# A change to a kernel

A Trainium2 kernel in raw Bass. Each change is traced through the code before it is run; then its result is given, and at the end why.

## The inputs

From the reference program:

~~~python
D_MODEL = 2048
BATCH = 1
SEQ = 2048
DEPTH = 1
CHUNK = 64
MEM_TOKENS = 256
MIX_WIDTH = D_MODEL
A_HEAD_DIM = 64
A_WIDTH = MIX_WIDTH // 2
A_HEADS = A_WIDTH // A_HEAD_DIM
A_KV_HEADS = max(1, A_HEADS // 8)
A_GROUP = A_HEADS // A_KV_HEADS
A_KV_WIDTH = A_KV_HEADS * A_HEAD_DIM
WINDOW = 128
WINDOW_CHUNKS = WINDOW // CHUNK
A_KEYS = WINDOW_CHUNKS * CHUNK
CONV_WIDTH = MIX_WIDTH // 4
CONV_TAPS = 3
MEM_HEADS = 4
MEM_WIDTH = MIX_WIDTH - A_WIDTH - CONV_WIDTH
MEM_HEAD_DIM = MEM_WIDTH // MEM_HEADS
N_BUCKETS = 32
MAX_DISTANCE = WINDOW
EPS = 1e-6
SPLIT_SIZES = (A_WIDTH, A_KV_WIDTH, A_KV_WIDTH, A_WIDTH,
               CONV_WIDTH, CONV_WIDTH, CONV_WIDTH, CONV_WIDTH,
               MEM_WIDTH, MEM_WIDTH)
IN_WIDTH = sum(SPLIT_SIZES)
kernel_name = "hymba_style_swa_sink_shortconv_memxattn_layer"
_drawn_inputs = setup_inputs
def setup_inputs(seed: int = 0) -> dict:
    key = jax.random.key(seed)
    ks = jax.random.split(key, 16)
    f32 = jnp.float32
    x = jax.random.normal(ks[0], (BATCH, SEQ, D_MODEL), f32)
    mem = jax.random.normal(ks[1], (BATCH, MEM_TOKENS, D_MODEL), f32)
    ln_gain = 1.0 + 0.02 * jax.random.normal(ks[2], (DEPTH, D_MODEL), f32)
    w_in = jax.random.normal(ks[3], (DEPTH, D_MODEL, IN_WIDTH), f32) * D_MODEL ** -0.5
    q_norm_a = 1.0 + 0.02 * jax.random.normal(ks[4], (DEPTH, A_HEAD_DIM), f32)
    k_norm_a = 1.0 + 0.02 * jax.random.normal(ks[5], (DEPTH, A_HEAD_DIM), f32)
    sinks = 0.5 * jax.random.normal(ks[6], (DEPTH, A_HEADS), f32)
    conv_w = jax.random.normal(ks[7], (DEPTH, CONV_TAPS, CONV_WIDTH), f32) * CONV_TAPS ** -0.5
    mem_ln_gain = 1.0 + 0.02 * jax.random.normal(ks[8], (DEPTH, D_MODEL), f32)
    w_mem_kv = jax.random.normal(ks[9], (DEPTH, D_MODEL, 2 * MEM_WIDTH), f32) * D_MODEL ** -0.5
    q_norm_m = 1.0 + 0.02 * jax.random.normal(ks[10], (DEPTH, MEM_HEAD_DIM), f32)
    k_norm_m = 1.0 + 0.02 * jax.random.normal(ks[11], (DEPTH, MEM_HEAD_DIM), f32)
    w_out = jax.random.normal(ks[12], (DEPTH, MIX_WIDTH, D_MODEL), f32) * MIX_WIDTH ** -0.5
    rel_bias = 0.5 * jax.random.normal(ks[13], (N_BUCKETS, A_HEADS), f32)
    return {"x": x, "mem": mem, "ln_gain": ln_gain, "w_in": w_in,
            "q_norm_a": q_norm_a, "k_norm_a": k_norm_a, "sinks": sinks, "conv_w": conv_w,
            "mem_ln_gain": mem_ln_gain, "w_mem_kv": w_mem_kv, "q_norm_m": q_norm_m,
            "k_norm_m": k_norm_m, "w_out": w_out, "rel_bias": rel_bias}
def setup_inputs(seed=0):
    import zlib
    import numpy as np
    out = dict(_drawn_inputs(seed))
    spreads = {}
    factors = {'ln_gain': 4.698,
     'q_norm_a': 57.51,
     'k_norm_a': 49.679,
     'sinks': 8.0,
     'mem_ln_gain': 41.3,
     'q_norm_m': 40.006,
     'k_norm_m': 40.375,
     'rel_bias': 8.0}
    for name, (base, spread) in spreads.items():
        noise = np.random.default_rng([zlib.crc32(name.encode()), seed]).standard_normal(out[name].shape)
        drawn = base * np.exp(spread * noise) if base else spread * noise
        out[name] = __import__('jax').numpy.asarray(drawn.astype(out[name].dtype))
    for name, factor in factors.items():
        out[name] = (out[name] * factor).astype(out[name].dtype)
    return out
~~~

## The kernel

This version passes the check below. Parts that the changes do not touch are left out, as marked.

~~~python
import itertools
import math
from contextlib import ExitStack
import numpy as np
import concourse.bass as bass
from concourse import mybir
F32 = mybir.dt.float32
F32R = mybir.dt.float32r
ALU = mybir.AluOpType
ACT = mybir.ActivationFunctionType
AX = mybir.AxisListType
P = 128
# ... lines 13 to 23 left out
GROUPS = SEQ // TOK
KT = D // P
TT = TOK // P
# ... lines 27 to 34 left out
GROUP_SLOTS = KV_SLOTS + SB_SLOTS * (len(BLOCKS) - 1)
MEM_SLOTS = 2 * SB_SLOTS
OUT_BASE = MEM_SLOTS + GROUPS * GROUP_SLOTS
# ... lines 38 to 62 left out
SCORES_AT = {s: u for u, s in enumerate(UNIT_SLOTS)}
# ... lines 64 to 72 left out
for _j, _b in enumerate(BLOCKS):
# ... lines 74 to 98 left out
            ("S4", "B22"))
T_ROW = {"T1": 0, "T3": 1, "T4": 2, "T2": 3}
OPENS = (0, 1, 4)
HALF_K = KT // 2
PRODUCT_SLOTS = 4
PAIR_SLOTS = len(PRODUCTS) * PRODUCT_SLOTS
PAIRS = 8
GATE_COLUMNS = ((G_A, G_A + 512), (G_C, G_M))
# ... lines 107 to 115 stand in the diff
STAGE_LOADS = 3
LAST_SILU_AT = 1
LAST_MIX_AT = {0: ("c21", 2, 4), 6: ("c12", 0, 2), 7: ("c12", 2, 4)}
MIXED_COUNT = {"c11": 0, "c22": 4, "c21": 8, "c12": 12}
X_LOAD_AT = {1: 0, 4: 1, 7: 2, 10: 3}
X_SQUARE_AT = {3: 0, 6: 1, 9: 2, 12: 3}
X_RSQRT_AT = {4: 0, 7: 1, 10: 2}
X_RSQRT_LATE_AT = {13: 3}
# ... lines 124 to 155 left out
def program(nc, x, mem, ln_gain, w_in, q_norm_a, k_norm_a, sinks, conv_w, mem_ln_gain, w_mem_kv,
# ... lines 157 to 161 left out
    with ctx:
# ... lines 163 to 186 left out
        w_hi, w_lo = w_both[:, 0], w_both[:, 1]
# ... lines 188 to 199 left out
        u2 = nc.alloc_sbuf_tensor_at("u2", [P, TT, 512], F32, offset=vals_at)
# ... lines 201 to 263 left out
        half_used = sem("half_used")
        dense_done = sem("dense_done")
# ... lines 266 to 336 left out
        a_lo_ready = sem("a_lo_ready")
        p1_kept = sem("p1_kept")
        sums_read = sem("sums_read")
        stage_in = sem("stage_in")
        stage_half_in = [sem(f"stage_half_in{n}") for n in range(2)]
        resid_added = sem("resid_added")
        stored = {c: sem(f"stored_{c}") for c in ("c11", "c12", "c21", "c22")}
# ... lines 344 to 347 left out
        def first_low_stands(eng, count):
            eng.wait_ge(lo_ready, lows_of(count) + 1)
        def second_low_stands(eng, count):
            if count in DVE_LOWS:
                eng.wait_ge(dve_low, DVE_LOWS.index(count) + 1)
            else:
                eng.wait_ge(lo_ready, lows_of(count) + 2)
        def product_stands(eng, r, i, t):
            n = r * len(PRODUCTS) + i
            if t < 3:
                eng.wait_ge(dense_done, OUT_DONE + 3 * n + t + 1)
            else:
                eng.wait_ge(half_used, 2 * (OUT_BASE + PRODUCT_SLOTS * (n + 1)))
        def product_banks(r, i):
            one, other = (ps_s, ps_t, ps_z, ps_o), acc
            first = (one, other) if r % 2 == 0 else (other, one)
            return first[i % 2]
# ... lines 365 to 368 left out
        def x_row(rows, k):
            return rows.rearrange("p (x k a) -> p k x a", k=4, a=32)[:, k % 4]
# ... lines 371 to 389 left out
        def a_parts(j, h):
            at = 2 * (j % 2) + h
            if j < 2:
                return a_hi_0[:, at, :], a_lo_0[:, at, :]
            return a_hi[:, at, :], a_lo[:, at, :]
        def buffer_free(eng, r, block):
            if r == 0:
                return
            if gating(r - 1):
                eng.wait_ge(mixed, 16 * nth_pair(r - 1) + MIXED_COUNT[block] + 4)
            else:
                eng.wait_ge(stored[block], 16 * nth_pair(r - 1) + 16)
        def reads_of(r):
            return sum(READS_A_PAIR - 4 * gating(n) for n in range(r))
# ... lines 404 to 414 left out
        def out_block(r, token_half, column_half):
            row, col = (r // 4) * 1024 + 512 * token_half, (r % 2) * 1024 + 512 * column_half
            return slice(row, row + 512), slice(col, col + 512)
        def sums_stand(eng, done, b, slots):
            if b < 3:
                eng.wait_ge(dense_done, done + b + 1)
            else:
                eng.wait_ge(half_used, 2 * slots)
# ... lines 423 to 426 left out
        def q_blocks(kind):
            return slice(12, 16) if kind == 2 else slice(4 * kind, 4 * kind + 4)
        def flat(rows, kind):
            return rows[:, q_blocks(kind), :].rearrange("p b t -> p (b t)")
        def mem_query(i, head):
            return flat(early, 2).rearrange("p (i h x) -> p i h x", i=4, h=M_HEADS)[:, i, head, :]
        def a_query(a, c, p):
            rows = slice(64 * (p // 2), 64 * (p // 2) + 64)
            return flat(early, a).rearrange("p (i t x) -> p i t x", i=4, t=TT)[
                rows, 2 * (c % 2) + p % 2, c // 2, :]
        def h_buffer(kq):
            return xt[:, :] if kq == 1 else tiles4(early, (0, None, 1, 3)[kq])
        def h_fetch(eng, group, kq, to, landed):
            eng.dma_start(to.rearrange("p (x y) -> p x y", y=4 * 32),
                          h_rows[group, :, :, P * kq:P * kq + P].rearrange("x p y -> p x y")
                          ).then_inc(landed, 16)
        def regions_scored(eng, g, kq):
            if kq == 0:
                eng.wait_ge(scored, g * UNITS + 8)
            elif kq == 1:
                eng.wait_ge(scored, g * UNITS + LAST_LOCAL + 1)
            elif kq == 2:
                eng.wait_ge(conv_step, (g + 1) * CONV_STEPS)
            else:
                eng.wait_ge(scored, g * UNITS + UNITS)
        def h_load(eng, g, kq):
            eng.wait_ge(h_stored, 16 * TT * (g + 1))
            if kq == 1:
                eng.wait_ge(x_flipped, (g + 1) * TT + 1)
            else:
                regions_scored(eng, g, (0, None, 1, 3)[kq])
            h_fetch(eng, g + 1, kq, h_buffer(kq), h_in[kq])
        def top_load(eng, kq):
            eng.wait_ge(h_stored, 16 * TT * GROUPS)
            regions_scored(eng, GROUPS - 1, kq)
            h_fetch(eng, 0, kq, tiles4(x_top, kq), top_in[kq])
        def low_load(eng, kq):
            eng.wait_ge(half_used, 2 * OUT_BASE - 16 + 4 * kq + 4)
            h_fetch(eng, 1, kq, tiles4(x_low, kq), low_in[kq])
# ... lines 466 to 473 left out
        def rows_in(src, tile):
            return src[P * tile:P * tile + P, :].rearrange("p (k c) -> p k c", c=P)
        def first_rows(tile):
            if tile < 2:
                return (xt if tile == 0 else stage[:, :, :].rearrange("p a b -> p (a b)"))[:, :] \
                    .rearrange("p (k c) -> p k c", c=P)
            half = (ungated, early)[(tile - 2) // 2]
            return tiles4(half, 2 + (tile - 2) % 2).rearrange("p (k c) -> p k c", c=P)
        def mem_load(eng, part, tile):
# ... lines 483 to 488 stand in the diff
                if not first:
                    second_low_stands(sp, count - 4)
                    first_low_stands(sp, count - 4)
                sp.dma_start(raw[:, slot_mod, :].rearrange("p (j c) -> p j c", c=src.shape[1]),
                             src.rearrange("(j p) c -> p j c", p=P)).then_inc(raw_in[slot_mod], 16)
            def move_probs(g, u):
                sp.wait_ge(turned, g * UNITS + u + 3)
                if g or u >= 2:
                    sp.wait_ge(valued, g * UNITS + u)
                for i in range(4):
                    sp.dma_start(probs_t[:, u % 2, i, :], blocks_t[32 * i:32 * i + 32, u % 2, :, :]
                                 ).then_inc(moved[u % 2], 16)
            def store_queries(g, kind):
                sp.wait_ge(q_turned, g * 3 + kind + 1)
                sp.wait_ge(q_in[kind], 16 * g)
                sp.dma_start(q_rows[kind].rearrange("i (c j) x -> (i c) (j x)", j=4),
                             flat(ungated, kind)).then_inc(q_out[kind], 16)
            def load_queries(g, kind):
                sp.wait_ge(q_out[kind], 16 * (g + 1))
                sp.dma_start(flat(early, kind).rearrange("p (i x) -> p i x", i=4),
                             q_rows[kind].rearrange("i p x -> p i x")).then_inc(q_in[kind], 16)
            def last_load(pos):
                what, kq = LAST_LOAD_POS[pos]
                (top_load if what == "top" else low_load)(sp, kq)
            def bias_store():
                sp.wait_ge(bias_sb, 1)
                sp.dma_start(bias_rows[:, :, 0:REL],
                             bias_out_rows.unsqueeze(1).broadcast_to([16, CHUNK, REL])
                             ).then_inc(bias_out, 16)
            def bias_load():
                sp.wait_ge(bias_out, 16)
                for n, e in itertools.product(range(4), range(2)):
                    sp.dma_start(
# ... lines 522 to 526 left out
            def vec(row, n, src):
                sp.dma_start(vec_rows[row:row + n, :], src).then_inc(vecs_in, 16)
            sp.dma_start(vec_rows[MEM_GAIN:MEM_GAIN + KT, :],
                         mem_ln_gain[0].rearrange("(k p) -> k p", p=P)).then_inc(mem_gain_in, 16)
            weights(0, 0, True, w_mem_kv[0:256, 0:512])
            for tile in range(2):
                mem_load(sp, 1, tile)
            weights(1, 1, True, w_mem_kv[256:512, 0:512])
            for tile in range(2):
                mem_load(sp, 2, tile)
# ... lines 537 to 539 left out
            for i, src in enumerate((q_norm_a, k_norm_a)):
                sp.dma_start(vec_rows[NORMS + i:NORMS + i + 1, :].rearrange("o (h d) -> o h d", h=2),
# ... lines 542 to 544 left out
            sp.dma_start(probs_t[0:BUCKETS, 0, :, :].rearrange("p a b -> p (a b)")[:, 0:REL],
                         one_hot).then_inc(c_dma, 16)
            sp.dma_start(rel_tab[:, :], rel_bias).then_inc(c_dma, 16)
            sp.dma_start(sink[:, :], sinks).then_inc(c_dma, 16)
            sp.dma_start(gain_of[:, :], gain_rows).then_inc(c_dma, 16)
# ... lines 550 to 552 left out
            for g in range(GROUPS):
                base = g * GROUP_SLOTS + MEM_SLOTS
                at = 0
                for name in BLOCKS:
                    c0 = COLUMN[name]
                    if name == "KV":
                        for s in range(KV_SLOTS):
                            if GROUP_SLOTS * g + s in MOVE_POS:
                                move_probs(*MOVE_POS[GROUP_SLOTS * g + s])
                            if g and s in H_LOAD_POS:
                                h_load(sp, g - 1, H_LOAD_POS[s])
# ... lines 564 to 582 left out
            sp.wait_ge(t_stored, 16 * SB_SLOTS * GROUPS)
            for j in range(OUT_SLOTS):
# ... lines 585 to 589 left out
                    row, half = 1024 * (name[1] == "2") + 256 * s, name[2] == "2"
                    if gating(r):
                        col = GATE_COLUMNS[r % 2][half]
                        src = w_in[row:row + 256, col:col + 512]
                    else:
                        col = 1024 * (r % 2) + 512 * half
                        src = w_out[row:row + 256, col:col + 512]
                if GROUP_SLOTS * GROUPS + j in MOVE_POS:
                    move_probs(*MOVE_POS[GROUP_SLOTS * GROUPS + j])
# ... lines 599 to 604 stand in the diff
            nc.gpsimd.memset(minus_half[:, :], -0.5).then_inc(c_pool, 1)
            pool.wait_ge(c_pool, 2)
            nc.gpsimd.affine_select(out=ident[:, :], in_=ident[:, :], compare_op=ALU.not_equal,
                                    fill=1.0, base=0, pattern=[[-1, P]],
                                    channel_multiplier=1).then_inc(c_pool, 1)
            pool.wait_ge(c_pool, 3)
            def low(slot_mod, count):
                for half in range(1 if count in DVE_LOWS else 2):
                    at = 2 * (slot_mod % 2) + half
                    pool.wait_ge(hi_ready, 2 * count + half + 1)
                    nc.gpsimd.tensor_tensor(w_lo[:, at, :],
                                            raw[:, slot_mod, HALF * half:HALF * half + HALF],
                                            w_hi[:, at, :].bitcast(F32),
# ... lines 618 to 621 left out
            def query_root(g, kind, part):
                cols = slice(16 * part, 16 * part + 16)
                rsqrt(q_scale[:, cols], q_mean[:, cols], 16, q_meaned, g * 3 + kind + 1, q_rstd)
# ... lines 625 to 657 left out
            for g in range(GROUPS):
                base = g * GROUP_SLOTS + MEM_SLOTS
                for s in range(GROUP_SLOTS):
# ... lines 661 to 673 left out
                    for kind, part in RSQRT_AT.get(s, ()):
                        query_root(g, kind, part)
                    if s in T_SUM_AT:
                        t_sum(g, *T_SUM_AT[s])
            def add_resid(r, block, first, made):
                to = {"c22": u3, "c21": p1, "c12": u2}[block]
                if block == "c21":
                    pool.wait_ge(stage_half_in[first // 2], 16 * nth_pair(r) + 16)
                else:
                    pool.wait_ge(stage_in, 16 * (STAGE_LOADS * nth_pair(r) + (2 if block == "c22" else 3)))
                for t in (first, first + 1):
                    pool.wait_ge(sums_read, reads_of(r) + made + (t + 1 if block == "c22" else 0))
                    nc.gpsimd.tensor_tensor(to[:, t, :], to[:, t, :], stage[:, t, :],
                                            ALU.add).then_inc(resid_added, 1)
            def mix(r, block, first, end):
                quarter, rows = gated_rows(r, block)
                gates = {"c11": stage, "c22": u3, "c21": p1, "c12": u2}[block]
                if first == 0:
                    pool.wait_ge(half_in[quarter + 4 * (block[1] == "2")], 16 * (r // 4) + 16)
                for t in range(first, end):
                    pool.wait_ge(silu_ready, 16 * nth_pair(r) + MIXED_COUNT[block] + t + 1)
                    to = rows[:, 4 * quarter + t, :]
                    nc.gpsimd.tensor_tensor(to, gates[:, t, :], to, ALU.mult).then_inc(mixed, 1)
            for j in range(OUT_SLOTS):
                if j + 2 < OUT_SLOTS:
                    low((j + 2) % 4, OUT_BASE + j + 2)
                r, at = j // PAIR_SLOTS, j % PAIR_SLOTS
                if gating(r):
                    if at in MIX_AT:
                        mix(r, *MIX_AT[at])
# ... lines 704 to 707 left out
        def _(act):
# ... lines 709 to 714 left out
            def high(slot_mod, count, early_slot=False):
                act.wait_ge(raw_in[slot_mod], (count - slot_mod) * 4 + 16)
                for half in range(2):
                    if not early_slot:
                        act.wait_ge(half_used, 2 * (count - 2) + half + 1)
                    nc.scalar.activation(w_hi[:, 2 * (slot_mod % 2) + half, :],
# ... lines 721 to 734 left out
            def first_square(at):
                tile = FIRST_SQUARE_AT[at]
                if tile < 2:
                    for part in range(len(MEM_PARTS)):
                        act.wait_ge(mem_in[2 * part + tile], 16)
# ... lines 740 to 761 left out
            def x_half_load(n):
                act.wait_ge(a_lo_ready, 2 * 2 * PAIR_SLOTS)
# ... lines 764 to 768 left out
            def half_load(r, n):
                if r < 2:
                    act.wait_ge(half_used, 2 * OUT_BASE)
                    act.wait_ge(rows_stored, 64 * (GROUPS - (n < 4)))
                else:
                    act.wait_ge(a_lo_ready, 2 * 4 * PAIR_SLOTS)
# ... lines 775 to 782 left out
            def mem_high(quad):
                tile, q = quad % 2, quad // 2
                act.wait_ge(x_turned, quad + 1)
                for j in range(4):
                    k = 4 * q + j
                    hi = nc.scalar.activation(mem_rows_hi[:, k, P * tile:P * tile + P],
                                              mem_banks[quad % 4][:, j * P:j * P + P],
                                              ACT.Copy, scale=mem_gain[:, k:k + 1])
                hi.then_inc(x_hi, 1)
            def h_high(g, k):
                act.wait_ge(h_in[k // 4], 16 * g + 16)
                act.wait_ge(half_used, 2 * (MEM_SLOTS + (g + 1) * GROUP_SLOTS - SB_SLOTS) + k + 1)
# ... lines 795 to 837 left out
            def evacuate(j, name, g, slots):
# ... lines 839 to 841 left out
                elif name in TOKEN_BLOCKS:
                    rows = early[:, q_blocks(j - 1), :]
                    if name == "QM":
                        act.wait_ge(h_stored, 16 * TT * (g + 1))
                    for t in range(4):
                        sums_stand(act, done, t, slots)
                        nc.scalar.activation(rows[:, t, :], acc[t][:, :],
# ... lines 849 to 894 left out
            def attention_out(g, u):
# ... lines 896 to 898 left out
                if kind == "M":
                    to = ungated[:, 12 + 2 * c:14 + 2 * c, :].rearrange(
                        "p b (t i q) -> p b t i q", t=TT, i=4)[:, :, :, a, :]
                    nc.scalar.activation(to, ps_o[:, 0:256].rearrange("p (h t q) -> p h t q", h=2, t=TT),
# ... lines 903 to 920 left out
            for s in range(MEM_SLOTS):
                if s == SB_SLOTS - 1:
                    act.wait_ge(x_rstd, MEM_SQUARED)
                    for m in range(2):
                        act.wait_ge(half_used, 2 * SB_SLOTS) if m else act.wait_ge(dense_done, 1)
                        nc.scalar.activation(stage[:, 2 + m, :], acc[m][:, :], ACT.Copy,
                                             scale=mem_scale[:, m:m + 1]).then_inc(bank_free[m], 1)
                if s == MEM_SLOTS - 1:
                    for m in range(2):
                        act.wait_ge(half_used, 2 * MEM_SLOTS) if m else act.wait_ge(dense_done, 2)
# ... lines 931 to 949 left out
            def a_high(j, h):
# ... lines 951 to 968 left out
                if j >= 2:
                    act.wait_ge(half_used, 2 * (OUT_BASE + j - 2) + h + 1)
# ... lines 971 to 974 left out
                nc.scalar.activation(in_32s(a_parts(j, h)[0]), a_source(j, h),
# ... lines 976 to 1023 left out
            def gate_silu(r, block):
                gp = nth_pair(r)
                if block == "c11":
                    if r == 0:
                        act.wait_ge(half_used, 2 * (OUT_BASE + 2))
                    else:
                        act.wait_ge(mixed, 16 * (gp - 1) + 4)
                        act.wait_ge(resid_added, 12 * 2 * (r // 4))
                for t in range(TT):
                    if block == "c11":
                        product_stands(act, r, 2, t)
                        nc.scalar.activation(stage[:, t, :], product_banks(r, 2)[t][:, :],
                                             ACT.Silu).then_inc(silu_ready, 1)
                    else:
                        i = {"c22": 4, "c21": 5, "c12": 6}[block]
                        act.wait_ge(sums_read, reads_of(r) + reads_in(r, i) - 4 + t + 1)
                        to = {"c22": u3, "c21": p1, "c12": u2}[block][:, t, :]
                        nc.scalar.activation(to, to, ACT.Silu).then_inc(silu_ready, 1)
            def rows_of(dram, r, token_half, column_half):
                rows, cols = out_block(r, token_half, column_half)
                return dram[rows, cols].rearrange("(t p) c -> p t c", p=P)
            for j in range(OUT_SLOTS):
                r, at = j // PAIR_SLOTS, j % PAIR_SLOTS
                n = nth_pair(r)
                if at == 1 and r and not gating(r - 1):
                    act.wait_ge(sums_read, reads_of(r))
                    act.dma_start(rows_of(out, r - 1, 0, 1), u2[:, :, :]).then_inc(stored["c12"], 16)
                if at == LAST_SILU_AT and r and gating(r - 1):
                    gate_silu(r - 1, "c12")
                if at == PRODUCT_SLOTS:
                    buffer_free(act, r, "c21")
                    for t in range(TT):
                        product_stands(act, r, 0, t)
                        nc.scalar.activation(p1[:, t, :], product_banks(r, 0)[t][:, :],
# ... lines 1058 to 1060 left out
                if j + 2 < OUT_SLOTS:
                    high((j + 2) % 4, OUT_BASE + j + 2)
# ... lines 1063 to 1075 left out
                if at == 2:
                    act.wait_ge(mixed, 32 * (r // 4) + 20)
                    act.wait_ge(resid_added, 12 * n)
                    act.dma_start(stage[:, :, :], rows_of(x, r, 0, 0)).then_inc(stage_in, 16)
                if at == 14:
                    act.wait_ge(sums_read, reads_of(r) + 8)
                    act.dma_start(rows_of(out, r, 0, 0), stage[:, :, :]).then_inc(stored["c11"], 16)
                if at == 16:
                    act.wait_ge(stored["c11"], 16 * n + 16)
                    act.dma_start(stage[:, :, :], rows_of(x, r, 1, 1)).then_inc(stage_in, 16)
                if at in (19, 20):
                    tiles = slice(2 * (at - 19), 2 * (at - 19) + 2)
                    act.wait_ge(resid_added, 12 * n + 2 * (at - 19) + 2)
                    act.dma_start(stage[:, tiles, :], rows_of(x, r, 1, 0)[:, tiles, :]
                                  ).then_inc(stage_half_in[at - 19], 16)
                if at == 23:
                    act.wait_ge(resid_added, 12 * n + 8)
                    act.dma_start(stage[:, :, :], rows_of(x, r, 0, 1)).then_inc(stage_in, 16)
                if at == 21:
                    act.wait_ge(sums_read, reads_of(r) + 16)
                    act.dma_start(rows_of(out, r, 1, 1), u3[:, :, :]).then_inc(stored["c22"], 16)
# ... lines 1097 to 1110 stand in the diff
            nc.vector.memset(keys[:, :, :], 0.0).then_inc(c_dve, 1)
            nc.vector.memset(v_carry[:, :], 0.0).then_inc(c_dve, 1)
            nc.vector.memset(carry[:, :, :], 0.0).then_inc(c_dve, 1)
            nc.vector.memset(prev_mask[:, :], MASKED).then_inc(unmasked, 1)
            dve.wait_ge(c_dve, 3)
            def first_mean(at):
                tile = FIRST_SQUARE_AT[at]
                dve.wait_ge(x_squares, at + 1)
                nc.vector.tensor_scalar(x_mean[:, tile:tile + 1], x_sq[:, tile:tile + 1], 1.0 / D, EPS,
                                        ALU.mult, ALU.add).then_inc(x_meaned, 1)
            def first_scale(at):
                tile = FIRST_SQUARE_AT[at]
                dve.wait_ge(x_rstd, at + 1)
                rows = first_rows(tile)
                nc.vector.tensor_scalar(rows, rows, x_scale[:, tile:tile + 1], None,
# ... lines 1126 to 1154 left out
            def weight_low(count):
                at = 2 * (count % 2) + 1
                dve.wait_ge(hi_ready, 2 * count + 2)
                nc.vector.tensor_tensor(w_lo[:, at, :], raw[:, count % 4, HALF:],
                                        w_hi[:, at, :].bitcast(F32), ALU.subtract).then_inc(dve_low, 1)
            def x_mean_of(g, n):
                dve.wait_ge(x_squares, 2 + TT + g * TT + n + 1)
                nc.vector.tensor_scalar(x_mean[:, 0:1], x_sq[:, 0:1], 1.0 / D, EPS,
                                        ALU.mult, ALU.add).then_inc(x_meaned, 1)
# ... lines 1164 to 1176 left out
            def x_gain(g, n):
                dve.wait_ge(x_flipped, g * TT + n + 2)
                rows = x_blocks[n % 2].rearrange("p (f a) -> p f a", a=32)
                nc.vector.tensor_tensor(rows, rows, gain_of[:, :].unsqueeze(2).broadcast_to(
                    [P, 4 * KT, 32]), ALU.mult).then_inc(x_gained, 1)
            def key_means(rows, sq, width, count, raw_wait, low_between=()):
                raw_wait()
                nc.vector.tensor_tensor(sq, rows, rows, ALU.mult).then_inc(k_squared, 1)
# ... lines 1185 to 1187 left out
                nc.vector.tensor_reduce(k_sq[:, :], sq.rearrange("p (h d) -> p h d", d=width), AX.X,
                                        ALU.add).then_inc(k_summed, 1)
                dve.wait_ge(k_summed, count)
                nc.vector.tensor_scalar(k_mean[:, :], k_sq[:, :], 1.0 / width, EPS,
                                        ALU.mult, ALU.add).then_inc(k_meaned, 1)
            def key_scale(rows, heads, width, count):
                dve.wait_ge(k_rstd, count)
                r = rows.rearrange("p (h d) -> p h d", d=width)
# ... lines 1196 to 1209 left out
            def values_low(g, slots):
                v = vals[:, :, :, :, :].rearrange("p w a b c -> p w (a b c)").bitcast(F32)
                w = vals[:, :, :, :, :].rearrange("p w a b c -> p w (a b c)")
                for t in range(TT):
                    dve.wait_ge(kv_copied, TT * g + t + 1)
                    to = stage[:, 2:4, t * P:t * P + P]
                    nc.vector.tensor_tensor(to, acc[t][:, 0:256].rearrange("p (a c) -> p a c", a=2), to,
                                            ALU.add).then_inc(bank_free[t], 1)
# ... lines 1218 to 1230 left out
            def query_means(g, kind):
                n = QCOLS[kind]
                dve.wait_ge(q_squared, g * 3 + kind + 1)
                nc.vector.tensor_reduce(
                    q_sq[:, 0:n], ungated[:, q_blocks(kind), :].rearrange(
                        "p t (h d) -> p (t h) d", h=n // 4), AX.X, ALU.add).then_inc(q_summed, 1)
                dve.wait_ge(q_summed, g * 3 + kind + 1)
                nc.vector.tensor_scalar(q_mean[:, 0:n], q_sq[:, 0:n], n / 4 / 512, EPS,
                                        ALU.mult, ALU.add).then_inc(q_meaned, 1)
            def scale_queries(g, kind, part):
                n = QCOLS[kind]
                dve.wait_ge(q_rstd, g * 5 + Q_PARTS_DONE[kind] - Q_PARTS[kind] + part + 1)
                t = slice(TT // Q_PARTS[kind] * part, TT // Q_PARTS[kind] * (part + 1))
                q = early[:, q_blocks(kind), :][:, t, :].rearrange("p t (h d) -> p (t h) d", h=n // 4)
                nc.vector.tensor_tensor(q, q, q_scale[:, 16 * part:16 * part + 16].unsqueeze(2)
                                        .broadcast_to([P, 16, 2048 // n]), ALU.mult
                                        ).then_inc(q_normed, 1)
            def turn_queries(g, kind, first, end):
                parts = Q_PARTS_DONE[kind] - Q_PARTS[kind] + (end - 1) // (TT // Q_PARTS[kind]) + 1
                dve.wait_ge(q_normed, g * 5 + parts)
                for t in range(first, end):
                    rows = early[:, q_blocks(kind), :][:, t, :].rearrange("p (h c j) -> p j h c", h=4, j=4)
                    if kind == 2:
                        to = flat(ungated, kind).rearrange("p (j h t a) -> p j h t a", j=4, h=4, t=TT)[
                            :, :, :, t, :]
                    else:
                        to = flat(ungated, kind).rearrange("p (j t h a) -> p j t h a", j=4, h=4, t=TT)[
                            :, :, t, :, :]
                    last = nc.vector.transpose(to, rows)
# ... lines 1260 to 1266 left out
            def attention_sum(g, u):
                dve.wait_ge(o_low, g * LOCAL_UNITS + LOCAL[u] + 1)
                a, c = UNIT[u][1:]
                hi = ps_o[0:64, :].rearrange("p (b h e q) -> p h b e q", b=4, h=2, e=2)
                for h in range(2):
                    o = ungated[64 * h:64 * h + 64, 4 * a:4 * a + 4, CHUNK * c:CHUNK * c + CHUNK
                                ].rearrange("p b (e q) -> p b e q", e=2)
                    last = nc.vector.tensor_tensor(o, hi[:, h], o, ALU.add)
# ... lines 1275 to 1282 left out
            def softmax(g, u):
# ... lines 1284 to 1295 left out
                else:
# ... lines 1297 to 1301 left out
                    for half in range(2):
                        last = nc.vector.tensor_tensor(
                            pb[:, 256 * half:256 * half + 256], pair_bank(2 * half)[:, 0:256],
                            bias[:, 4 * a + 2 * half:4 * a + 2 * half + 2, :].rearrange(
                                "p b k -> p (b k)"), ALU.add)
                    last.then_inc(biased, 1)
                    dve.wait_ge(biased, A + 1)
                    if c == 0:
                        dve.wait_ge(unmasked, min(g, 1) + 1)
                        prev = pb.rearrange("p (b k) -> p b k", b=4)[:, :, 0:CHUNK]
                        nc.vector.tensor_scalar(prev, prev, prev_mask[:, 0:1], None,
                                                ALU.add).then_inc(masked, 1)
# ... lines 1314 to 1320 left out
                    nc.vector.tensor_tensor(sink_in[:, :], sink_p[:, 4 * a:4 * a + 4], shift[:, :],
                                            ALU.add).then_inc(sink_ready, 1)
                    beside_exp(g, UNIT_SLOTS[u])
                    dve.wait_ge(exped, U + 2)
                    nc.vector.tensor_tensor(denom[:, :], total[:, :], sink_exp,
                                            ALU.add).then_inc(denom_ready, 1)
# ... lines 1327 to 1340 left out
            def conv_block(g, b):
# ... lines 1342 to 1347 left out
                link(nc.vector.scalar_tensor_tensor(
                    out=y[:, 1:], in0=u[:, 0:TOK - 1], scalar=taps[:, 1, b:b + 1], in1=y[:, 1:],
                    op0=ALU.mult, op1=ALU.add), 1)
                link(nc.vector.scalar_tensor_tensor(
                    out=y[:, 2:], in0=u[:, 0:TOK - 2], scalar=taps[:, 0, b:b + 1], in1=y[:, 2:],
                    op0=ALU.mult, op1=ALU.add), 2)
            def edge_products(g):
# ... lines 1355 to 1362 left out
                nc.vector.tensor_tensor(edge[:, :, 0], edge[:, :, 0], edge_of[:, :],
                                        ALU.add).then_inc(edge_step, 1)
            def conv_edges(g):
# ... lines 1366 to 1368 left out
                nc.vector.tensor_tensor(y, y, edge[:, :, :], ALU.add).then_inc(conv_step, 1)
# ... lines 1370 to 1409 left out
            for i, width in enumerate((A_HEAD, M_HEAD)):
# ... lines 1411 to 1440 left out
            def a_sum(j, h):
# ... lines 1442 to 1446 left out
                elif name == "S1":
                    ins = (a_tile(r, "top", k), s2, ALU.add)
# ... lines 1449 to 1457 left out
                dve.wait_ge(a_lo_ready, 2 * (j - 1) + h + 1)
                nc.vector.tensor_tensor(in_32s(s_sum[:, h, :]), *ins).then_inc(s_made, 1)
            def a_low(j, h):
                dve.wait_ge(a_hi_ready, 2 * j + h + 1)
                hi, lo = a_parts(j, h)
                nc.vector.tensor_tensor(in_32s(lo), a_source(j, h), in_32s(hi.bitcast(F32)),
                                        ALU.subtract).then_inc(a_lo_ready, 1)
            def s2_tiles(r, n):
# ... lines 1466 to 1476 left out
                for k in (k0, k0 + 1):
                    low = a_tile(r, "low", k)
                    dve.wait_ge(s2_step, 16 * (r // 2) + 4 * n + (k - k0) + 1)
                    nc.vector.tensor_tensor(low, low, a_tile(r, "low", HALF_K + k),
                                            ALU.add).then_inc(s2_step, 1)
            def last_mix(r, block, first, end):
                quarter, rows = gated_rows(r, block)
                gates = {"c21": p1, "c12": u2}[block]
# ... lines 1485 to 1487 left out
                for t in range(first, end):
                    dve.wait_ge(silu_ready, 16 * nth_pair(r) + MIXED_COUNT[block] + t + 1)
                    to = rows[:, 4 * quarter + t, :]
                    nc.vector.tensor_tensor(to, gates[:, t, :], to, ALU.mult).then_inc(mixed, 1)
            def combine(r, i):
                out_to, addend = {1: (u2, p1), 2: (stage, stage), 3: (u3, p1), 4: (u3, u3), 5: (p1, p1),
                                  6: (u2, u2)}[i]
                if i == 1:
                    dve.wait_ge(p1_kept, 4 * r + 4)
                    buffer_free(dve, r, "c12")
                elif i == 3:
                    buffer_free(dve, r, "c22")
                elif i == 4 and gating(r):
                    dve.wait_ge(sums_read, reads_of(r) + reads_in(r, 3))
                elif not gating(r):
                    if i == 2:
                        dve.wait_ge(stage_in, 16 * (STAGE_LOADS * nth_pair(r) + 1))
                    elif i == 4:
                        dve.wait_ge(resid_added, 12 * nth_pair(r) + 4)
                    elif i == 5:
                        dve.wait_ge(resid_added, 12 * nth_pair(r) + 8)
                    elif i == 6:
                        dve.wait_ge(resid_added, 12 * nth_pair(r) + 12)
                for t in range(TT):
# ... lines 1512 to 1517 stand in the diff
                for s in range(GROUP_SLOTS):
                    if last and s >= GROUP_SLOTS - 2:
                        for h in range(2):
                            a_low(s - GROUP_SLOTS + 2, h)
                    if s in LAST_SLOT:
                        evacuate(*LAST_SLOT[s], g, base + s + 1)
                    if s == KV_SLOTS:
                        def kv_raw():
# ... lines 1526 to 1542 left out
                    for kind, part in SCALE_AT.get(s, ()):
                        scale_queries(g, kind, part)
# ... lines 1545 to 1558 left out
            for j in range(OUT_SLOTS):
                r, at = j // PAIR_SLOTS, j % PAIR_SLOTS
                if at in COMBINE_AT and (j or at):
                    i = COMBINE_AT[at]
                    if i != 2 or not gating(r):
                        combine(r - (i == 6), i)
                if j + 2 < OUT_SLOTS:
                    for h in range(2):
                        a_sum(j + 2, h)
                    for h in range(2):
                        a_low(j + 2, h)
                if at in COMBINE_LATE_AT:
                    combine(r, COMBINE_LATE_AT[at])
                if r and gating(r - 1) and at in LAST_MIX_AT:
# ... lines 1573 to 1579 stand in the diff
            pe.sem_inc(valued, 1)
            pe.wait_ge(c_pool, 3)
            pe.wait_ge(mem_gain_in, 16)
            nc.tensor.transpose(ps_o[:, 0:KT], vec_rows[MEM_GAIN:MEM_GAIN + KT, :], ident[0:KT, 0:KT]
                                ).then_inc(vecs_turned, 1)
            def split_product(dst, st, mv, first, last):
                nc.tensor.matmul(dst, st[0], mv[0], start=first, stop=False)
                nc.tensor.matmul(dst, st[0], mv[1], start=False, stop=False)
                return nc.tensor.matmul(dst, st[1], mv[0], start=False, stop=last)
            def in_order(inner, banks, bank_major):
                if bank_major:
                    return [(h, kk, b) for b in range(banks) for h in range(2) for kk in range(inner)]
                return [(h, kk, b) for h in range(2) for b in range(banks) for kk in range(inner)]
            def feature_slot(s, par, count, uses):
                edge_slot = s == 0 or s == SB_SLOTS - 1
                first_low_stands(pe, count)
                if edge_slot:
                    second_low_stands(pe, count)
                for h, kk, b in in_order(1, 4, edge_slot):
                    if s == 0 and h == 0:
                        pe.wait_ge(bank_free[b], uses)
                    if not edge_slot and h == 1 and b == 0:
                        second_low_stands(pe, count)
                    k, c = 2 * s + h, P * b
                    last = split_product(
                        acc[b][:, :], (w_hi[:, 2 * par + h, c:c + P], w_lo[:, 2 * par + h, c:c + P]),
                        (h_hi[:, k, :], h_lo[:, k, :]), k == 0, k == KT - 1)
                    if s == SB_SLOTS - 1 and h == 1 and b < 3:
                        last.then_inc(dense_done, 1)
                    if b == 3:
                        last.then_inc(half_used, 1)
            def token_slot(s, slots, par, count, uses, hi, lo, tiles, tiles_low=None):
# ... lines 1612 to 1615 left out
                first_low_stands(pe, count)
                if edge_slot:
                    second_low_stands(pe, count)
                for h, kk, t in in_order(inner, tiles, edge_slot):
                    if tiles_low is not None and h == kk == 0:
                        pe.wait_ge(x_free, tiles_low + t)
                    if s == 0 and uses is not None and h == kk == 0:
                        pe.wait_ge(bank_free[t], uses)
                    if not edge_slot and h == 1 and t == kk == 0:
                        second_low_stands(pe, count)
                    k, c = per * s + inner * h + kk, width * kk
                    last = split_product(
                        acc[t][:, 0:width], (hi[:, k, P * t:P * t + P], lo[:, k, P * t:P * t + P]),
                        (w_hi[:, 2 * par + h, c:c + width], w_lo[:, 2 * par + h, c:c + width]),
                        s == h == kk == 0, s == slots - 1 and h == 1 and kk == inner - 1)
                    if s == slots - 1 and h == 1 and kk == inner - 1 and t < tiles - 1:
                        last.then_inc(dense_done, 1)
                    if t == tiles - 1 and kk == inner - 1:
                        last.then_inc(half_used, 1)
            def key_value_slot(s, par, count, uses):
                width = SLOT // 4
                edge_slot = s == 0 or s == KV_SLOTS - 1
                first_low_stands(pe, count)
                if edge_slot:
                    second_low_stands(pe, count)
                for h, kk, t in in_order(2, TT, edge_slot):
                    if s == 0 and h == kk == 0:
                        pe.wait_ge(bank_free[t], uses)
                    if not edge_slot and h == 1 and t == kk == 0:
                        second_low_stands(pe, count)
                    k, cols = 4 * s + 2 * h + kk, slice(width * kk, width * kk + width)
                    tokens = slice(P * t, P * t + P)
                    final = s == KV_SLOTS - 1 and h == kk == 1
                    nc.tensor.matmul(acc[t][:, :], h_hi[:, k, tokens], w_both[:, :, 2 * par + h, cols],
                                     start=k == 0, stop=final, skip_group_check=True)
                    last = nc.tensor.matmul(acc[t][:, 0:width], h_lo[:, k, tokens],
                                            w_hi[:, 2 * par + h, cols], start=False, stop=final,
                                            skip_group_check=True)
                    if final and t < TT - 1:
                        last.then_inc(dense_done, 1)
                    if t == TT - 1 and kk == 1:
                        last.then_inc(half_used, 1)
            def product_slot(j):
                r, i, s = j // PAIR_SLOTS, j % PAIR_SLOTS // PRODUCT_SLOTS, j % PRODUCT_SLOTS
                banks, par = product_banks(r, i), j % 2
                first_low_stands(pe, OUT_BASE + j)
                pe.wait_ge(a_lo_ready, 2 * j + 1)
                for h in range(2):
                    if h == 1:
                        second_low_stands(pe, OUT_BASE + j)
                        pe.wait_ge(a_lo_ready, 2 * j + 2)
                    for t in range(TT):
                        if s == h == 0:
                            before_product(r, i, t)
                        cols = slice(P * t, P * t + P)
                        at = 2 * par + h
                        first = s == h == 0 and i in OPENS
                        hi, lo = a_parts(j, h)
                        if gating(r):
                            st, mv = (w_hi[:, at, cols], w_lo[:, at, cols]), (hi, lo)
                        else:
                            st, mv = (hi[:, cols], lo[:, cols]), (w_hi[:, at, :], w_lo[:, at, :])
                        nc.tensor.matmul(banks[t][:, :], st[0], mv[0],
                                         start=first, stop=False, skip_group_check=True)
                        nc.tensor.matmul(banks[t][:, :], st[0], mv[1],
                                         start=False, stop=False, skip_group_check=True)
                        last = nc.tensor.matmul(banks[t][:, :], st[1], mv[0],
                                                start=False, stop=s == 3 and h == 1,
                                                skip_group_check=True)
                        if s == 3 and h == 1 and t < 3:
# ... lines 1686 to 1691 stand in the diff
                elif i > 2:
                    if i == 4 and gating(r):
                        pe.wait_ge(silu_ready, 16 * nth_pair(r) + t + 1)
                    else:
                        pe.wait_ge(sums_read, reads_of(r) + (reads_in(r, i - 2) - 4) + t + 1)
                elif r:
                    pe.wait_ge(sums_read, reads_of(r - 1) + reads_in(r - 1, 5 + i) - 4 + t + 1)
                elif i == 0:
                    if t < 3:
# ... lines 1701 to 1721 left out
            def scores(g, u):
# ... lines 1723 to 1741 left out
                else:
# ... lines 1743 to 1746 left out
                    for p in PAIR_ORDER:
                        rows = slice(64 * (p // 2), 64 * (p // 2) + 64)
                        last = nc.tensor.matmul(pair_bank(p)[:, P * (p % 2):P * (p % 2) + P],
                                                a_query(a, c, p),
                                                keys[rows, a, CHUNK * c:CHUNK * c + KEYS],
# ... lines 1752 to 1821 left out
            for g in range(GROUPS):
                base = g * GROUP_SLOTS + MEM_SLOTS
                at = 0
                for j, name in enumerate(BLOCKS):
                    uses = g * USES + MEM_USES + j
                    for s in range(KV_SLOTS if name == "KV" else SB_SLOTS):
# ... lines 1828 to 1830 left out
                            key_value_slot(s, at % 2, base + at, uses)
                        elif name in TOKEN_BLOCKS:
                            token_slot(s, SB_SLOTS, at % 2, base + at, uses, h_hi, h_lo, TT)
                        else:
                            feature_slot(s, at % 2, base + at, uses)
                        if at in VALUES_AT:
                            values(g, VALUES_AT[at])
                        if at in SCORES_AT:
                            scores(g, SCORES_AT[at])
# ... lines 1840 to 1847 stand in the diff
    import concourse.bacc as bacc
    from concourse.bass_utils import run_bass_kernel_spmd
    nc = bacc.Bacc("TRN2", target_bir_lowering=False, num_devices=1, dynamic_dma_scratch_size=4096)
    arrays, args = {}, []
    for name in _INS:
        a = np.ascontiguousarray(inputs[name])
        if name == "sinks":
            a = a[0].reshape(A_KV, 4, 2).transpose(1, 0, 2)
            a = np.ascontiguousarray(np.repeat(np.repeat(a.reshape(4, 4), 2, axis=1), 32, axis=0))
# ... lines 1857 to 1876 left out
~~~

## The check

Each version is built for the chip and then run in the instruction-level simulator with its race detector on. The run must end, and the outputs must be finite and agree with the reference within bounds. A version can fail by a data race, a semaphore race, a deadlock, NaN or inf, wrong values, a read of memory that it has not written, or a refusal by the build. The simulator fills memory that was never written with NaN and refuses most reads of bytes that still belong to an earlier tile.

## Change 1, to the kernel above

~~~diff
--- before.py
+++ after.py
@@ -107,9 +107,11 @@
 OUT_SLOTS = PAIRS * PAIR_SLOTS
 COMBINE_AT = {8: 1, 13: 2, 20: 4, 0: 6}
 COMBINE_LATE_AT = {17: 3, 25: 5}
+LAST_PARTS = ((0, slice(0, 512)), (1, slice(0, 512)), (2, slice(0, 512)), (3, slice(0, 256)),
+              (3, slice(256, 512)))
 READS_A_PAIR = 4 * (len(PRODUCTS) - 1)
 SILU_AT = {12: "c11", 21: "c22", 26: "c21"}
-MIX_AT = {18: ("c11", 0, 2), 19: ("c11", 2, 4), 21: ("c22", 0, 2), 26: ("c22", 2, 4),
+MIX_AT = {18: ("c11", 0, 2), 19: ("c11", 2, 4), 21: ("c22", 0, 3), 26: ("c22", 3, 4),
           27: ("c21", 0, 2)}
 RESID_AT = {18: ("c22", 0, 8), 19: ("c22", 2, 8), 20: ("c21", 0, 12), 21: ("c21", 2, 12),
             26: ("c12", 0, 4), 27: ("c12", 2, 4)}
@@ -483,6 +485,12 @@
             first, end = MEM_PARTS[part]
             eng.dma_start(first_rows(tile)[:, first:end, :], rows_in(mem, tile)[:, first:end, :]
                           ).then_inc(mem_in[2 * part + tile], 16)
+        def last_store(eng, n):
+            t, part = LAST_PARTS[n]
+            rows, cols = out_block(PAIRS - 1, 0, 1)
+            eng.wait_ge(sums_read, reads_of(PAIRS) - TT + n + 1)
+            eng.dma_start(out[rows, cols].rearrange("(t p) c -> t p c", p=P)[t][:, part],
+                          u2[:, t, part]).then_inc(stored["c12"], 16)
         @block.sync
         def _(sp):
             def weights(slot_mod, count, first, src):
@@ -599,6 +607,7 @@
                 if GROUP_SLOTS + j in LAST_LOAD_POS:
                     last_load(GROUP_SLOTS + j)
                 weights(j % 4, OUT_BASE + j, False, src)
+            last_store(sp, len(LAST_PARTS) - 1)
         @block.gpsimd
         def _(pool):
             nc.gpsimd.memset(ident[:, :], 0.0).then_inc(c_pool, 1)
@@ -1097,14 +1106,11 @@
                 if at == 27:
                     act.wait_ge(sums_read, reads_of(r) + 20)
                     act.dma_start(rows_of(out, r, 1, 0), p1[:, :, :]).then_inc(stored["c21"], 16)
-            for t in range(TT):
-                act.wait_ge(sums_read, reads_of(PAIRS) - TT + t + 1)
-                rows, cols = out_block(PAIRS - 1, 0, 1)
-                act.dma_start(out[rows, cols].rearrange("(t p) c -> t p c", p=P)[t], u2[:, t, :]
-                              ).then_inc(stored["c12"], 16)
+            for n in range(len(LAST_PARTS) - 1):
+                last_store(act, n)
             for c in ("c11", "c21", "c22"):
                 act.wait_ge(stored[c], 16 * PAIRS // 2)
-            act.wait_ge(stored["c12"], 16 * (PAIRS // 2 - 1 + TT))
+            act.wait_ge(stored["c12"], 16 * (PAIRS // 2 - 1 + len(LAST_PARTS)))
         @block.vector
         def _(dve):
             dve.sem_inc(x_flipped, 1)
@@ -1512,6 +1518,19 @@
                     product_stands(dve, r, i, t)
                     nc.vector.tensor_tensor(out_to[:, t, :], product_banks(r, i)[t][:, :],
                                             addend[:, t, :], ALU.add).then_inc(sums_read, 1)
+            def last_part_stands(n):
+                t = LAST_PARTS[n][0]
+                if t < 3:
+                    product_stands(dve, PAIRS - 1, 6, t)
+                else:
+                    dve.wait_ge(half_used, 2 * (OUT_BASE + OUT_SLOTS) - (len(LAST_PARTS) - 1 - n))
+            def last_sums():
+                dve.wait_ge(resid_added, 12 * (PAIRS // 2))
+                for n, (t, cols) in enumerate(LAST_PARTS):
+                    last_part_stands(n)
+                    to = u2[:, t, cols]
+                    nc.vector.tensor_tensor(to, product_banks(PAIRS - 1, 6)[t][:, cols], to,
+                                            ALU.add).then_inc(sums_read, 1)
             for g in range(GROUPS):
                 base = g * GROUP_SLOTS + MEM_SLOTS
                 last = g == GROUPS - 1
@@ -1573,7 +1592,7 @@
                     last_mix(r - 1, *LAST_MIX_AT[at])
                 if r % 2 == 0 and 1 <= at <= PRODUCT_SLOTS:
                     s2_tiles(r, at - 1)
-            combine(PAIRS - 1, 6)
+            last_sums()
         @block.tensor
         def _(pe):
             pe.sem_inc(turned, 2)
@@ -1686,6 +1705,22 @@
                             last.then_inc(dense_done, 1)
                         if t == 3:
                             last.then_inc(half_used, 1)
+            def last_slot():
+                j = OUT_SLOTS - 1
+                banks, par = product_banks(PAIRS - 1, 6), j % 2
+                first_low_stands(pe, OUT_BASE + j)
+                second_low_stands(pe, OUT_BASE + j)
+                pe.wait_ge(a_lo_ready, 2 * j + 2)
+                for t, part in LAST_PARTS:
+                    cols = slice(P * t, P * t + P)
+                    for h in range(2):
+                        hi, lo = a_parts(j, h)
+                        at = 2 * par + h
+                        for st, w in ((hi, w_hi), (hi, w_lo), (lo, w_hi)):
+                            last = nc.tensor.matmul(banks[t][:, part], st[:, cols], w[:, at, part],
+                                                    start=False, stop=h == 1 and st is lo,
+                                                    skip_group_check=True)
+                    last.then_inc(dense_done if t < 3 else half_used, 1)
             def before_product(r, i, t):
                 if i == 2:
                     pe.wait_ge(p1_kept, 4 * r + t + 1)
@@ -1840,8 +1875,9 @@
                         if at == K_TURN_SLOT:
                             turn_keys(g)
                         at += 1
-            for j in range(OUT_SLOTS):
+            for j in range(OUT_SLOTS - 1):
                 product_slot(j)
+            last_slot()
 _INS = ["x", "mem", "ln_gain", "w_in", "q_norm_a", "k_norm_a", "sinks", "conv_w", "mem_ln_gain",
         "w_mem_kv", "q_norm_m", "k_norm_m", "w_out", "rel_bias"]
 def kernel(**inputs):
~~~

### Trace

1. The hunks, in order.
- `LAST_PARTS`: five (tile, columns) parts; tile 3 is split into 0:256 and 256:512.
- `MIX_AT`: the c22 mix on GpSimd goes from (0,2),(2,4) to (0,3),(3,4), at slots 21 and 26; touches `silu_ready`, `mixed`, `u3`.
- `last_store(eng, n)`: a DMA of `u2[:, t, part]` to `out`; waits `sums_read`, raises `stored["c12"]`.
- SP issues `last_store(sp, 4)` after its last `weights`.
- ACT issues `last_store` for n = 0..3; the final `stored["c12"]` wait counts five DMAs.
- `last_part_stands` and `last_sums` on DVE: five adds out of `product_banks(7, 6)` into `u2`; waits `dense_done`, `half_used`, `resid_added`.
- `last_sums()` replaces `combine(PAIRS - 1, 6)`.
- `last_slot` on PE: the last slot part by part, both h inside each part.
- The PE loop ends one slot earlier and calls `last_slot()`.

2. Constants. `combine` names i = 1..6, so `PRODUCTS` has 7 entries, `PAIR_SLOTS` = 28, `OUT_SLOTS` = 224, j = 223, r = 7, i = 6, s = 3. `for t in range(TT)` with `t < 3` and `t == 3` gives TT = 4. `product_banks(7, 6)`: r is odd, `first = (other, one)`, `first[0]` = `acc`. Each `acc[t]` is written `[:, :]` with 512 columns, which fills one 2 KiB bank in fp32. Pair 7 is not gating, since the old tail stores its `u2` to `out`.

3. Waits that leave with `product_slot(223)`. It held `first_low_stands`, `a_lo_ready >= 447`, `second_low_stands`, `a_lo_ready >= 448`; `before_product` applies only at `s == h == 0`. `last_slot` waits on both lows and on `a_lo_ready >= 2 * j + 2` = 448 before any matmul. Can the earlier wait hang? `a_low(223, 1)` needs `a_hi_ready`, and `a_high` waits `half_used >= 2 * (OUT_BASE + 221) + 2`, raised by slot 221. The low weights hang on `high`, which waits on `count - 2` as well. Both producers depend on earlier slots only.

4. Accumulation. All of `last_slot` has `start=False`, as slot s = 3 had; i = 6 is not in `OPENS`. The operands match the non-gating branch: `(hi, w_hi), (hi, w_lo), (lo, w_hi)`, with `w[:, at, part]` giving as many columns as `banks[t][:, part]`. Every column of each bank gets six matmuls, as before. No bit is cleared, so the halves add to what slots 220..222 left.

5. Semaphore totals on PE. Old slot 223: `dense_done` +3, `half_used` +2 (t = 3 at h = 0 and h = 1). New: parts 0, 1, 2 raise `dense_done`, parts 3 and 4 raise `half_used`. Write H = 2 * (`OUT_BASE` + 224). Before the slot the count is H - 2; it becomes H - 1 after part 3 and H after part 4. The value H - 1 now means "columns 0:256 of `acc[3]` are complete". Other readers of H - 1 would be `high` or `a_high` for slot 225, which `j + 2 < OUT_SLOTS` excludes.

6. `last_sums` by hand. The first wait is `resid_added >= 48`; `combine` waited `12 * nth_pair(7) + 12`, and the old `16 * PAIRS // 2` shows four non-gating pairs, so `nth_pair(7)` = 3 and 48 agrees.
- n = 0, 1, 2: `product_stands(dve, 7, 6, t)` waits `dense_done >= OUT_DONE + 165 + t + 1`, raised by the last matmul into `acc[t]`. PE then moves to another tensor.
- n = 3: `dve.wait_ge(half_used, H - (5 - 1 - 3))` = H - 1. DVE reads `acc[3][:, 0:256]`.
- n = 4: waits H and reads `acc[3][:, 256:512]`, after all matmuls.

7. Does the read at n = 3 overlap PE's writes? After the matmul that raises H - 1, `last_slot` goes straight to part 4: six matmuls into `banks[3][:, 256:512]`. The loop `for t, part in LAST_PARTS` holds no wait; nothing such as `sums_read` holds PE back until the n = 3 add ends. DVE is released at the moment part 4 begins. The read and the writes share no byte, but share bank `acc[3]` on all 128 partitions. The Trainium skill, "PSUM — Partial Sum Buffer", states that a TensorE write and a VectorE read on one bank and quadrant collide even at disjoint columns, and that the guard must go by bank and quadrant, not by address. No semaphore orders this pair on any schedule. This is a PSUM bank conflict.

8. Could `acc[3]` span two banks, so that the halves separate? `product_slot` writes `banks[t][:, :]` in one matmul, and the same page limits one matmul output to one bank. Both halves therefore lie in the same bank, and step 7 stands.

9. Stores. Let R = `reads_of(8)`. Before the tail `sums_read` is R - 4; the five adds bring it to R - 3 .. R + 1. `last_store(n)` waits R - 4 + n + 1: n = 0 gives R - 3, n = 4 gives R + 1. Each matches its own add, all from DVE's in-order queue. Sources `u2[:, 3, 0:256]` and `u2[:, 3, 256:512]` are disjoint, as are the destinations in `out`. SP and ACT may both issue plain copies.

10. `stored["c12"]`. Three earlier stores give 48; five more give 128 = 16 * (3 + 5). Two queues now raise it, but the only wait past 48 is the full total, which needs all eight DMAs. The last `buffer_free(dve, 7, "c12")` waits at most 48, ahead of `last_sums`. SP's store follows `weights(223)`, and nothing waits on SP afterwards except ACT's final wait, so no cycle forms.

11. `MIX_AT`. At slot 21 Pool now also waits `silu_ready >= 16 * n + 4 + 3`. ACT makes it in `gate_silu(r, "c22")` at its slot 21 (`SILU_AT`), which waits on `sums_read` from `combine(r, 4)` at DVE's slot 20. Does ACT need Pool past slot 21 first? Pool issues `low(j + 2)` before `mix` in the same slot, and ACT's `high` waits on PE and SP, which at that point need lows up to slot 23 at most. The four c22 silus come from one call, so t = 2 depends on no later Pool step than t = 1. The call site of `SILU_AT` is left out. The order of `mixed` increments is unchanged: c22 tiles 0, 1, 2, 3 give 5..8, and tile 2 waits for its own silu before reading `u3[:, 2, :]`.

12. Weighing. Counts, accumulation, stores and the mix shift all close on printed lines. The one open fault is step 7: DVE's read of `acc[3][:, 0:256]` against PE's writes to `acc[3][:, 256:512]`, unordered on every schedule. The bytes are disjoint, so the values themselves could come out right if only addresses were compared; the check counts a bank conflict as a race. The forecast is a data race in the form of a PSUM bank conflict in the last slot.

Verdict before the run: it fails with a data race (chance of passing: 22 in 100).

### Result

The version failed with a data race.

~~~text
PsumBankConflict: PSUM bank conflict (core 0): DVE READ(acc3) and the earlier PE WRITE(acc3) both use PSUM bank 3, partitions 0-31, and nothing orders them: the earlier instruction is PE instruction #11403 and engine DVE is only synchronized with PE instructions through #11397.
Prior Instruction I-28661 :  PE Matmult out=[dt.float32@acc3_set+256:[[512, 128], [1, 256]]] in=[dt.float32r@w_both_set+1792:[[4096, 128], [1, 256]], dt.float32r@a_lo_58_set+1920:[[2048, 128], [1, 128]]] start_tensor_calc=False stop_tensor_calc=True tile_size=(128, 128) tile_position=(0, 0)  update:S[half_used]++1
Current Instruction I-15178 : DVE TensorTensor wait:S[half_used]>=895 out=[dt.float32@u2_54_set+1536:[[2048, 128], [1, 256]]] in=[dt.float32@acc3_set:[[512, 128], [1, 256]], dt.float32@u2_54_set+1536:[[2048, 128], [1, 256]]] op=AluOpType.add  update:S[sums_read]++1
~~~

## Trying a fix

Step 7 found this. PE #11403 is part 4's last matmul, at acc3+256; DVE's `half_used` >= 895 (H - 1) reaches only #11397, part 3's last. DVE must read `acc[3]` after both parts, so both adds need H = 896; a PE wait would stall part 4.

~~~diff
--- before.py
+++ after.py
@@ -1524,5 +1524,5 @@
                     product_stands(dve, PAIRS - 1, 6, t)
                 else:
-                    dve.wait_ge(half_used, 2 * (OUT_BASE + OUT_SLOTS) - (len(LAST_PARTS) - 1 - n))
+                    dve.wait_ge(half_used, 2 * (OUT_BASE + OUT_SLOTS))
             def last_sums():
                 dve.wait_ge(resid_added, 12 * (PAIRS // 2))
~~~

Both tile 3 adds now wait for 896, the total that the last matmul of part 4 raises, so no PE write to the bank is left unordered. The count is reached without any help from DVE, so no deadlock arises. The two adds, their `sums_read` counts and the five stores stay as they were. What remains is a fault hidden behind the first, for example in the stores from SP and ACT sharing `stored["c12"]`; the counts there close. Chance of passing: 94 in 100.

The patched version passed the check.

The run confirms that no conflict is left in the simulator; the patched version was not run on a chip. The patch cures the fault. It gives up the overlap of the n = 3 add with part 4; a PE wait on `sums_read` before part 4 would keep the add early. "without any help from DVE" is false: `last_slot` waits `a_lo_ready`, which DVE's `a_low` raises, though ahead of `last_sums`.

## Why change 1 failed

The Trainium skill, "PSUM — Partial Sum Buffer", sets the rule: guard by bank and quadrant, not by address. By that page a chip is harmed too (not run): the overlap raises `PSUM_COLLISION`, and colliding reads mostly return wrong data. Before the change, `combine` called `product_stands`, which for t = 3 waits the full `half_used` count, raised by the bank's last matmul.

The trace in hindsight. Step 7 decided it, with step 8 confirming one bank. The message bears out step 12: though the bytes are disjoint, the conflict is counted per bank and partitions. It also confirms `acc3` as fp32 with rows of 512. Several steps leaned on left-out lines: step 2 inferred TT, `PRODUCTS` and the non-gating pair 7; steps 3 and 5 assumed the j passed to `a_high`, whose call site is left out; step 6 inferred `nth_pair(7)` = 3; step 11 lacked the `SILU_AT` call site. The patched version keeps the stores and `MIX_AT` of steps 9 to 11. They passed together with the rest, in the simulator only, and no run tested either hunk alone.

To carry over. When a change splits one PSUM bank into parts so that VectorE or ScalarE can read one part early, check whether TensorE still writes another part of the same bank and quadrant after the increment the reader waits on. The reader must wait for the last matmul of the group into that bank and quadrant, or TensorE must wait for the read before it writes on, or the parts must lie in different banks or different quadrants.
